# A change to a kernel

A Trainium2 kernel in raw Bass. Each change is traced through the code before it is run; then its result is given, and at the end why.

## The inputs

From the reference program:

~~~python
D_MODEL = 1024
BATCH = 1
SEQ = 512
DEPTH = 1
DEC_BATCH = 8
DEC_SEQ = 8
PAST_LEN = 1024
PAGE_SIZE = 128
C_CONV = 512
CONV_K = 31
N_HEADS = 8
N_KV = 2
HEAD_DIM = 64
HPG = N_HEADS // N_KV
CMP_BLOCK = 32
CMP_STRIDE = 16
CMP_RATIO = CMP_BLOCK // CMP_STRIDE
SEL_BLOCK = 64
N_SEL = 16
WINDOW = 512
Q_BLOCK = 128
ROPE_THETA = 10000.0
FORCE_BONUS = 1000.0
NEG_INF = -1e30
N_GROUPS = 4
EXP_PER_GROUP = 8
N_EXPERTS = N_GROUPS * EXP_PER_GROUP
TOP_K_IN_GROUP = 2
D_EXPERT = 128
EPS = 1e-6
KV_W = N_KV * HEAD_DIM
IN_SPLITS = (2 * C_CONV, N_HEADS * HEAD_DIM, KV_W, KV_W, KV_W, KV_W, KV_W, KV_W, 3 * N_HEADS, 2 * D_MODEL)
IN_COLS = sum(IN_SPLITS)
kernel_name = 'hybrid_conformer_nsa_hmoe_step'
~~~

The reference program's inputs, by name, type and shape:

~~~text
x_prompt: float32 [1, 512, 1024]
x_sample: float32 [8, 8, 1024]
cache_k_cmp: float32 [1, 80, 128, 2, 64]
cache_v_cmp: float32 [1, 80, 128, 2, 64]
cache_k_sel: float32 [1, 80, 128, 2, 64]
cache_v_sel: float32 [1, 80, 128, 2, 64]
state_k_win: float32 [1, 8, 512, 2, 64]
state_v_win: float32 [1, 8, 512, 2, 64]
state_conv: float32 [1, 8, 30, 512]
page_table: int32 [8, 8]
g_mix: float32 [1, 1024]
w_in: float32 [1, 1024, 4376]
w_dw: float32 [1, 31, 512]
b_dw: float32 [1, 512]
conv_norm_g: float32 [1, 512]
conv_norm_b: float32 [1, 512]
w_conv_out: float32 [1, 512, 1024]
w_ck1: float32 [1, 32, 64, 64]
b_ck1: float32 [1, 64]
w_ck2: float32 [1, 64, 64]
w_cv1: float32 [1, 32, 64, 64]
b_cv1: float32 [1, 64]
w_cv2: float32 [1, 64, 64]
w_nsa_out: float32 [1, 512, 1024]
w_o: float32 [1, 1024, 1024]
g_ffn: float32 [1, 1024]
w_rg: float32 [1, 1024, 4]
b_rg: float32 [1, 4]
w_re: float32 [1, 1024, 32]
b_re: float32 [1, 32]
w_gate: float32 [1, 32, 1024, 128]
w_up: float32 [1, 32, 1024, 128]
w_down: float32 [1, 32, 128, 1024]
g_final: float32 [1024]
~~~

## The kernel

This version passes the check below. Parts that the changes do not touch are left out, as marked.

~~~python
from contextlib import ExitStack
import numpy as np
import concourse.bass as bass
from concourse import mybir
F32 = mybir.dt.float32
BF16 = mybir.dt.bfloat16
I32 = mybir.dt.int32
U16 = mybir.dt.uint16
ALU = mybir.AluOpType
ACT = mybir.ActivationFunctionType
AX = mybir.AxisListType
P = 128
D = 1024
KD = D // P
SEQ, DB, DS = 512, 8, 8
NS_TOK = DB * DS
T = SEQ + NS_TOK
NT = (T + P - 1) // P
TS = [min(P, T - P * i) for i in range(NT)]
QT = SEQ // P
C = 512
CC = C // P
TAPS = 31
PAD = TAPS - 1
HD = 64
# ... lines 26 to 33 left out
WB = WIN // P
# ... lines 35 to 46 left out
EPS = 1e-6
NEG = -1e30
U0, Q0, KV0, NG0, MG0, NCOL = 0, 1024, 1536, 2304, 2328, 4376
KVN = MG0 - KV0
# ... lines 51 to 57 stand in the diff
          ("raw", 1, 2), ("raw", 1, 3), ("q", 2), ("raw", 1, 4), ("raw", 1, 5), ("rope", 1), ("raw", 1, 6), ("raw", 1, 7), ("own", 1), ("rope", 2),
          ("w1", 1), ("w1own", 1), ("q", 3), ("w2", 1), "w2own", ("rope", 3)]
J_ATT = len(ORDER)
ORDER += [("keys", 0, 0), ("keys", 0, 1)] + mg_jobs(0, 4) + ["mean"] + mg_jobs(4, 8) + [("keys", 0, 2)] + mg_jobs(8, 10) + ["var"] + mg_jobs(10, 24)
ORDER += [("small", 0), ("mg", 24), ("pcn", 0), ("mg", 25), ("imp", 0), ("mg", 26), ("head", 0), ("mg", 27)]
for p in range(DB // 2):
    more = p + 1 < DB // 2
    ORDER += [("sel", p)] + [("turn", p - 1)] * (p > 0) + [("keys", p + 1, n) for n in (2, 0, 1)] * more + [("small", p + 1)] * more + [("mg", 28 + p)]
    ORDER += [("pt", p), ("pt2", p)] + [("pcn", p + 1)] * more + [("out", p)] + [("imp", p + 1), ("head", p + 1)] * more
ORDER += [("turn", DB // 2 - 1)]
assert len(set(ORDER)) == len(ORDER)
JOB = {name: n for n, name in enumerate(ORDER)}
HOMES = {"sel": 0, "pt": 0, "small": 1, "pt2": 1, "imp": 1, "pcn": 2, "head": 2, "out": 3, "turn": 3}
PLACE, USED = [], [0] * SLOTS
for n, name in enumerate(ORDER):
# ... lines 73 to 77 left out
LATER = [USED[s] - len(range(s, len(ORDER), SLOTS)) for s in range(SLOTS)]
def home_of(j):
    return PLACE[j] if j < len(ORDER) else (j % SLOTS, j // SLOTS + LATER[j % SLOTS])
J_OUT = len(ORDER)
# ... lines 82 to 96 left out
def build(nc, a):
    o = a["outs"]
    with ExitStack() as ctx:
        def sem(name):
            return ctx.enter_context(nc.semaphore(name))
# ... lines 102 to 104 left out
        def slot(j):
            return ps[:, home_of(j)[0], :]
# ... lines 107 to 118 left out
        def claim(pe, j, it=None, per=0, after=()):
            wants = [want(x, it, per, 1) for x in after]
            if home_of(j)[1]:
                wants.append(want(j, it, per, 0))
            highest(pe, emptied, wants)
        def take(eng, *jobs, it=None, per=0):
            highest(eng, filled, [want(j, it, per, 1) for j in jobs])
        def result_of(eng, *jobs, it=None, per=0):
            highest(eng, emptied, [want(j, it, per, 1) for j in jobs])
        def fill(ins, j):
            ins.then_inc(filled[home_of(j)[0]], 1)
        def give(ins, j):
            ins.then_inc(emptied[home_of(j)[0]], 1)
# ... lines 132 to 135 left out
            def do(self, ins):
                self.n += 1
                ins.then_inc(self.s, 1)
                self.sync()
# ... lines 140 to 152 left out
        h = sb("h", [P, NT, D])
        xT = sb("xT", [P, KD, T])
        mgT = sb("mgT", [P, 2 * KD, T])
        keep1 = sb("keep1", [P, NT * KVN + NT * 2 * P])
# ... lines 157 to 162 left out
        ident = sb("ident", [P, P])
# ... lines 164 to 172 left out
        gmix = sb("gmix", [P, KD])
# ... lines 174 to 182 left out
        pmod = sb("pmod", [P, 4])
        ss = sb("ss", [P, 3, 8])
        rs = sb("rs", [P, 3, 8])
        mhalf = sb("mhalf", [P, 8])
# ... lines 187 to 212 left out
        wdw = cut(4000, CC, TAPS, base=k3)
# ... lines 214 to 216 left out
        kv = cut(0, NT, KVN, base=k1)
        rot = cut(NT * KVN, NT, 2, P, base=k1)
# ... lines 219 to 221 left out
        xs = cut(0, NT, D)
        wkv = cut(0, KD, KVN, base=mg_flat)
# ... lines 224 to 227 left out
        anew = cut(11648, CC, NS_TOK)
        wdr = cut(11904, C, parts=TAPS)
        cst = cut(12416, 2, C)
# ... lines 231 to 244 left out
        Pc = [cut(3584 + 256 * s, QT * NKV, STR_P) for s in range(2)]
# ... lines 246 to 269 left out
        wco = cut(0, CC, D, base=k1)
        wno = [cut(1024 * c, D, base=k2) for c in range(3)] + [cut(12700, D)]
        gfin = cut(3072, D, base=k2)
        mt = cut(11072, 2, T)
        wo = cut(0, KD, D)
        xs2 = cut(0, NT, D, base=k1)
# ... lines 276 to 287 left out
        ye = [cut(1024 * s, D, base=cv_flat) for s in range(2)]
        sil = [cut(2048 + P * s, P, base=cv_flat) for s in range(2)]
        xe = [cut(1024 * s, D, base=k2) for s in range(3)] + [cut(0, D, base=oT_flat)]
        hid = [cut(13312 + P * s, P) for s in range(2)]
        hidT = [cut(13568 + P * s, P) for s in range(2)]
        got = [cut(0, NT, D, base=k1), cut(0, NT, D)]
# ... lines 294 to 300 left out
        xT_flat = xT[:, :, :].rearrange("p a b -> p (a b)")
# ... lines 302 to 304 left out
        WU = D
        gu_homes = [(k3, 0), (k3, 2), (None, 10), (None, 0), (None, 2), (None, 5), (xT_flat, 0), (k1, 0), (k1, 2)]
        dn_homes = [(None, 8), (None, 9), (None, 12), (oT_flat, 1), (None, 4), (None, 7), (xT_flat, 2), (xT_flat, 3), (k1, 4)]
        HOMES_W = len(gu_homes)
        wgu = [cut(WU * n, 2, KD, P, base=b) for b, n in gu_homes]
        wdn = [cut(WU * n, D, base=b) for b, n in dn_homes]
# ... lines 311 to 317 stand in the diff
        s_xs = sem("s_xs")
        s_dve = sem("s_dve")
        s_act = sem("s_act")
# ... lines 321 to 409 left out
        w_in_v = a["w_in"][0].rearrange("(k p) n -> p k n", p=P)
# ... lines 411 to 433 left out
        idx_loads = [(pidx[n * 64:(n + 1) * 64, r:r + 1], pt[2 * r + n, :].unsqueeze(1).to_broadcast([NPG, 8]).unsqueeze(2)) for n in range(2) for r in range(DB // 2)]
        quad_pt = pt.rearrange("b (h p) -> p (b h)", h=2)
        idx_loads += [(pidx[n * 32:(n + 1) * 32, DB // 2:], quad_pt[n:n + 1, :].to_broadcast([32, 2 * DB])) for n in range(4)]
        ALL_CONST = 16 * len(consts)
        firsts = [(ident[:, :], a["c_ident"]), (mhalf[:, :], a["c_mhalf"]), (gmix[:, :], a["g_mix"].rearrange("l (k p) -> p (l k)", p=P))]
# ... lines 439 to 464 left out
        cbank, obank = ps[:, 3, 0:512], ps[:, 3, 512:1024]
        cscores = cbank[:, 0:QT * NKV * STR_P].rearrange("p (n k) -> p n k", k=STR_P)
        cstat = [stats[:, 16 * NU + 24 * c:16 * NU + 24 * c + 24].rearrange("p (s n) -> p s n", s=3) for c in range(HPG)]
# ... lines 468 to 477 stand in the diff
                col = U0 + (1 - n % 2) * C + n // 2 * P
                sp.dma_start(wring[n % 4], w_in_v[:, :, col:col + P]).then_inc(s_wring[n % 4], 16)
            def compress_weights(name):
                for r in range(2):
                    sp.dma_start(w1[:, :, r * HD:(r + 1) * HD],
# ... lines 483 to 489 stand in the diff
                glu_weights(n)
            wqv = a["w_in"][0, :, Q0:Q0 + C].rearrange("(k p) (g c e) -> p k g c e", p=P, g=NKV, c=HPG)
            for c in range(HPG):
# ... lines 493 to 497 left out
            def mg_weights(n):
                if n >= 3:
                    take(sp, JOB["mg", 2 * n - 5])
                sp.dma_start(wmg[n % 3], w_in_v[:, :, MG0 + n * P:MG0 + (n + 1) * P]).then_inc(s_wmg[n % 3], 16)
# ... lines 502 to 542 left out
            for i in range(QT):
                sp.dma_start(h[:, i, :], a["x_prompt"][0, i * P:(i + 1) * P, :]).then_inc(s_x, 16)
            sp.dma_start(h[0:NS_TOK, QT, :], a["x_sample"].rearrange("b t d -> (b t) d")).then_inc(s_x, 16)
# ... lines 546 to 552 left out
            def down(x, e=None):
                sp.dma_start(wdn[x % HOMES_W].unsqueeze(1), a["w_down"][0, expert_of(x) if e is None else e].rearrange("e f n -> f e n")).then_inc(s_wd[x % HOMES_W], 16)
            take(sp, J_OUT - 1)
            sp.dma_start(wo, a["w_o"][0].rearrange("(k p) n -> p k n", p=P)).then_inc(s_wo, 16)
            sp.dma_start(gfin, a["g_final"].rearrange("(o n) -> o n", o=1).to_broadcast([P, D])).then_inc(s_gfin, 16)
# ... lines 558 to 564 left out
            sp.dma_start(brow[:, 0:NG], a["b_rg"].to_broadcast([P, NG])).then_inc(s_wr, 16)
            sp.dma_start(brow[:, NG:NR], a["b_re"].to_broadcast([P, NE])).then_inc(s_wr, 16)
            sp.dma_start(tri, a["c_tri"]).then_inc(s_wr, 16)
            sp.dma_start(cidx, a["c_idx"].to_broadcast([P, N_CIDX])).then_inc(s_wr, 16)
# ... lines 569 to 571 left out
            def rows_kept(i):
                sp.wait_ge(s_xs, NT + i + 1)
                sp.dma_start(a["xscratch"][i * P:i * P + TS[i], :], xs2[0:TS[i], i, :]).then_inc(s_scat, 16)
            for i in range(QT):
# ... lines 576 to 581 left out
            for i in range(QT, NT):
# ... lines 583 to 644 left out
            for i in range(NT):
                for n in range(2):
                    sp.dma_start(got[n][0:TS[i], i, :], a["yscratch"][n * T + i * P:n * T + i * P + TS[i], :]).then_inc(s_got[i], 16)
            for i in range(NT):
                sp.wait_ge(s_final, i + 1)
                if i < QT:
                    sp.dma_start(o["y_prompt"][0, i * P:(i + 1) * P, :], h[:, i, :]).then_inc(s_out, 16)
                else:
                    sp.dma_start(o["y_sample"].rearrange("b t d -> (b t) d"), h[0:NS_TOK, i, :]).then_inc(s_out, 16)
# ... lines 654 to 657 left out
            sp.wait_ge(s_moved, 16 * 3)
        def on(t, i):
            return slice(0, TS[i])
        def halves(x):
# ... lines 662 to 671 stand in the diff
                c = slice(i, i + 1)
                st.do(nc.gpsimd.tensor_scalar(rs[:, n, c], ss[:, n, c], 1.0 / D, EPS, ALU.mult, ALU.add))
                nc.gpsimd.tensor_tensor(rs[:, n, c], rs[:, n, c], mhalf[:, c], ALU.pow).then_inc(s_pow, 1)
        def spread(copy, how, j, u):
# ... lines 676 to 688 left out
        def _(pool):
            st = Steps(pool, s_pool)
            nc.gpsimd.memset(ss[:, :, :], 1.0).then_inc(s_pads, 1)
            nc.gpsimd.memset(aP[:, :, 0:PAD], 0.0).then_inc(s_pads, 1)
            nc.gpsimd.memset(pre, 0.0).then_inc(s_pads, 1)
# ... lines 694 to 701 stand in the diff
            for name, st_name in (("k_win_s", "state_k_win"), ("v_win_s", "state_v_win")):
                pool.dma_start(o[name][0, :, 0:WIN - DS].rearrange("b r g d -> b (r g d)"),
                               a[st_name][0, :, DS:WIN].rearrange("b r g d -> b (r g d)")).then_inc(s_moved, 16)
            pool.dma_start(o["conv_s"][0, :, 0:PAD - DS, :], a["state_conv"][0, :, DS:PAD, :]).then_inc(s_moved, 16)
            def rope(i):
                result_of(pool, JOB["kv", i])
                r = on(h, i)
                x = kv[r, i, 2 * P:6 * P].rearrange("p (s x) -> p s x", x=2 * P)[:, :, 0:P].rearrange("p s (g h e) -> p s g h e", g=NKV, h=2)
                y = rot[r, i, :, :].rearrange("p s (g h e) -> p s g h e", g=NKV, h=2)
                full = [TS[i], 2, NKV, 32]
                for g in range(NKV):
                    co = cosR[r, i, :].unsqueeze(1).to_broadcast([TS[i], 2, 32])
                    si = sinR[r, i, :].unsqueeze(1).to_broadcast([TS[i], 2, 32])
# ... lines 715 to 720 left out
                    ins = nc.gpsimd.tensor_tensor(y[:, :, g, 1, :], t0, t1, ALU.add)
# ... lines 722 to 726 left out
                rope(i)
            pool.wait_ge(s_idx, 16 * len(idx_loads))
            nc.gpsimd.tensor_scalar(gidx[:, 0:DB // 2], pidx[:, 0:DB // 2], float(PAGE // 16), pmod[:, 0:1], ALU.mult, ALU.add)
            st.do(nc.gpsimd.tensor_scalar(gidx[:, DB // 2:], pidx[:, DB // 2:], float(PAGE // 4), pmod[:, 1:2], ALU.mult, ALU.add))
# ... lines 731 to 737 stand in the diff
                rope(i)
            def new_inputs(c):
                result_of(pool, JOB["ga", c])
                nc.gpsimd.tensor_copy(aS[:, c, :, PAD:], anew[:, c, :].rearrange("p (b t) -> p b t", t=DS)).then_inc(s_anew, 1)
            pool.wait_ge(s_rope, NT)
            pool.dma_start(tok(o["k_sel_p"]), rot[:, 0:QT, 0, :]).then_inc(s_kvout, 16)
            pool.dma_start(tok(o["v_sel_p"]), kv[:, 0:QT, 3 * P:4 * P]).then_inc(s_kvout, 16)
            pool.dma_start(tok(o["k_win_p"]), rot[:, 0:QT, 1, :]).then_inc(s_kvout, 16)
            pool.dma_start(tok(o["v_win_p"]), kv[:, 0:QT, 5 * P:6 * P]).then_inc(s_kvout, 16)
            S64 = slice(0, NS_TOK)
            for name, src in (("k_cmp_s", kv[S64, QT, 0:P]), ("v_cmp_s", kv[S64, QT, P:2 * P]),
                              ("k_sel_s", rot[S64, QT, 0, :]), ("v_sel_s", kv[S64, QT, 3 * P:4 * P])):
                pool.dma_start(rows(o[name]), src).then_inc(s_kvout, 16)
            for b in range(DB):
                rb = slice(b * DS, (b + 1) * DS)
                pool.dma_start(o["k_win_s"][0, b, WIN - DS:WIN].rearrange("t g d -> t (g d)"), rot[rb, QT, 1, :]).then_inc(s_kvout, 16)
                pool.dma_start(o["v_win_s"][0, b, WIN - DS:WIN].rearrange("t g d -> t (g d)"), kv[rb, QT, 5 * P:6 * P]).then_inc(s_kvout, 16)
# ... lines 755 to 761 left out
            pool.dma_start(a["gscratch"], gates[S64, QT, :]).then_inc(s_gsw, 16)
            pool.wait_ge(s_gsw, 16)
            for b in range(DB):
                src = a["gscratch"][b * DS:(b + 1) * DS, :].rearrange("t (h r) -> h t r", r=3)
                pool.dma_start(gS[(b % 2) * 64:(b % 2) * 64 + 64, b // 2, :], src).then_inc(s_gs, 16)
# ... lines 767 to 778 left out
            result_of(pool, JOB["cso"])
# ... lines 780 to 797 left out
            def queries_of(pair):
                y, z = qbd[pair % 2], kdyn[pair % 2]
                for s in range(2):
                    for g in range(NKV):
                        src = qs[:, s, :, pair * 2 * DS:(pair + 1) * 2 * DS].rearrange("p c (b t) -> p b c t", b=2)
                        dst = y[:, s, :, g * HPG * DS:(g + 1) * HPG * DS].rearrange("p b (c t) -> p b c t", t=DS)
                        nc.gpsimd.tensor_scalar(dst, src, pmod[:, 2 + g:3 + g], None, ALU.mult).then_inc(s_qbd, 1)
# ... lines 805 to 833 left out
            scales_by_tile(pool, st, 1)
# ... lines 835 to 840 left out
            def rows_out(p):
                result_of(pool, J_MOE + 4 * p + 2, J_MOE + 4 * p + 3)
# ... lines 843 to 859 left out
            scales_by_tile(pool, st, 2)
        @block.scalar
        def _(act):
# ... lines 863 to 876 stand in the diff
            for i in range(NT):
                j = JOB["kv", i]
                take(act, j)
                if i < QT:
                    give(nc.scalar.activation(kv[:, i, :], slot(j)[:, 0:KVN], ACT.Copy), j)
                else:
                    half = KVN // 2
                    nc.scalar.activation(kv[0:NS_TOK, i, 0:half], slot(j)[0:NS_TOK, 0:half], ACT.Copy)
                    give(nc.scalar.activation(kv[0:NS_TOK, i, half:], slot(j)[NS_TOK:P, 512:512 + half], ACT.Copy), j)
                if i == QT - 1:
                    result_of(act, j)
                    act.dma_start(tok(o["k_cmp_p"]), kv[:, 0:QT, 0:P]).then_inc(s_kcout, 16)
                    act.dma_start(tok(o["v_cmp_p"]), kv[:, 0:QT, P:2 * P]).then_inc(s_kcout, 16)
            result_of(act, JOB["kv", QT])
            for i in range(NT):
                nc.scalar.activation(gates[on(kv, i), i, :], kv[on(kv, i), i, 6 * P:KVN], ACT.Sigmoid).then_inc(s_gates, 1)
            def gate_sigmoid(c):
                j = JOB["gs", c]
                take(act, j)
                if c >= 2:
                    result_of(act, JOB["ga", c - 2])
                give(nc.scalar.activation(halves(sg[c % 2]), tokens(j), ACT.Sigmoid), j)
            def spread_raw(n, *us):
                for u in us:
                    j = JOB["raw", n, u]
                    take(act, j)
                    give(spread(nc.scalar.activation, (ACT.Copy,), j, u), j)
            def spread_raw_own(n):
                j = JOB["own", n]
                take(act, j)
                give(spread_own(nc.scalar.activation, (ACT.Copy,), j), j)
            def upper_halves(n):
                j = JOB["w1", n]
                take(act, j)
                nc.scalar.activation(upper[:, :, 0:STR_S], slot(j)[HD:P, :].rearrange("p (g n) -> p g n", g=NKV), ACT.Copy).then_inc(s_upper, 1)
                j = JOB["w1own", n]
                take(act, j)
                nc.scalar.activation(upper[:, :, STR_S:STR], slot(j)[HD:P, 0:2 * STR_P].rearrange("p (g n) -> p g n", g=NKV), ACT.Copy).then_inc(s_upper, 1)
            def compress_silu(n):
                result_of(act, JOB["w1", n], JOB["w1own", n])
                nc.scalar.activation(upper, pre, ACT.Silu).then_inc(s_silu, 1)
            def queries(c):
                j = JOB["q", c]
                take(act, j)
                nc.scalar.activation(halves(qT[:, c, :]), tokens(j), ACT.Copy, scale=HD ** -0.5)
                give(nc.scalar.activation(qs[:, 0, c, :], tokens(j)[:, 1, T // 2 - NS_TOK:], ACT.Copy, scale=HD ** -0.5), j)
# ... lines 923 to 932 left out
            nc.scalar.activation(cso[0:PAD, 0, :], slot(j)[0:PAD, 0:C], ACT.Copy)
            give(nc.scalar.activation(cso[0:NS_TOK, 1, :], slot(j)[0:NS_TOK, C:2 * C], ACT.Copy), j)
# ... lines 935 to 948 left out
            give(nc.scalar.activation(vcS[:, :, :].rearrange("p b n -> p (b n)"), slot(j)[0:HD, :], ACT.Copy), j)
            def merge_gate(n, src):
                half = T // 2
                return nc.scalar.activation(mgT[:, n // 2, (n % 2) * half:(n % 2 + 1) * half], src[:, 0:half], ACT.Sigmoid)
# ... lines 953 to 971 left out
            def cmp_turned(c):
# ... lines 973 to 975 left out
                nc.scalar.activation(PcT, cbank[0:2 * STR_P, :], ACT.Copy).then_inc(s_cpt, 1)
            def probs_turned(u):
# ... lines 978 to 981 left out
                nc.scalar.activation(x.prob_t[:, 1, 0:x.width], turned[1][:, 0:x.width], ACT.Copy).then_inc(s_pt[1], 1)
            def heads_out(c):
                act.wait_ge(s_pv, (c + 1) * PER_C)
                nc.scalar.activation(oT[:, c, 0:SEQ], obank, ACT.Copy).then_inc(s_oT, 1)
# ... lines 986 to 1013 left out
            def cmp_turned(pair):
                j = JOB["pcn", pair]
                take(act, j)
                give(nc.scalar.activation(pcT[0:NCS, :], slot(j)[0:NCS, 0:P], ACT.Copy), j)
# ... lines 1018 to 1021 left out
            give(nc.scalar.activation(halves(rstd), tokens(j), ACT.Copy), j)
# ... lines 1023 to 1032 left out
            give(nc.scalar.activation(halves(rstd), tokens(j), ACT.Copy), j)
# ... lines 1034 to 1037 left out
            for c in range(CC):
                act.wait_ge(s_cn, c + 1)
                nc.scalar.activation(cv[:, c, :], cv[:, c, :], ACT.Silu, scale=cng[:, c:c + 1], bias=cnb[:, c:c + 1]).then_inc(s_silc, 1)
# ... lines 1041 to 1045 left out
            def sample_pair(pair):
# ... lines 1047 to 1061 left out
                nc.scalar.activation(PTs[:, 8:12, :].rearrange("p a b -> p (a b)"), slot(j)[:, 0:512], ACT.Copy)
                nc.scalar.activation(PTn[0:DS, 0:2, :].rearrange("p a b -> p (a b)"), slot(j)[0:DS, 512:768], ACT.Copy)
                give(nc.scalar.activation(PTn[0:NCS, 2, :], slot(j)[0:NCS, 768:896], ACT.Copy), j)
# ... lines 1065 to 1068 left out
            for i in range(NT):
                result_of(act, JOB["wo", i])
                nc.scalar.activation(xs2[on(h, i), i, :], h[on(h, i), i, :], ACT.Square, accum_out=ss[on(h, i), 1, i:i + 1]).then_inc(s_sq, 1)
# ... lines 1072 to 1075 left out
            def activate(p):
                j = J_MOE + 4 * p
                take(act, j + 1)
                if p >= 2:
                    result_of(act, j - 7)
                nc.scalar.activation(sil[p % 2], slot(j + 1)[:, 0:F], ACT.Silu).then_inc(s_sil, 1)
            def results(p):
# ... lines 1083 to 1085 left out
                for half in range(2):
                    take(act, j + 2 + half)
                    give(nc.scalar.activation(ye[p % 2][:, half * 512:(half + 1) * 512], slot(j + 2 + half)[:, 0:512], ACT.Copy), j + 2 + half)
# ... lines 1089 to 1099 left out
            for i in range(NT):
                act.wait_ge(s_hy, i + 1)
                nc.scalar.activation(got[0][on(h, i), i, :], h[on(h, i), i, :], ACT.Square, accum_out=ss[on(h, i), 2, i:i + 1]).then_inc(s_sq, 1)
        @block.vector
# ... lines 1104 to 1117 stand in the diff
                result_of(dve, JOB["gs", c])
                half = T // 2
                V.tensor_tensor(aP[:, c, PAD:PAD + half], tokens(j)[:, 0, :], sg[c % 2][:, 0:half], ALU.mult)
                V.tensor_tensor(aP[:, c, PAD + half:], tokens(j)[:, 1, 0:SEQ - half], sg[c % 2][:, half:SEQ], ALU.mult)
# ... lines 1122 to 1126 left out
            def tap(c, k):
                if k == 0:
                    result_of(dve, JOB["ga", c])
                    V.tensor_scalar(cv[:, c, 0:SEQ], aP[:, c, 0:SEQ], wdw[:, c, 0:1], bdw[:, c:c + 1], ALU.mult, ALU.add).then_inc(s_tap[c], 1)
                else:
                    dve.wait_ge(s_tap[c], k)
                    V.scalar_tensor_tensor(cv[:, c, 0:SEQ], aP[:, c, k:k + SEQ], wdw[:, c, k:k + 1], cv[:, c, 0:SEQ], ALU.mult, ALU.add).then_inc(s_tap[c], 1)
# ... lines 1134 to 1144 left out
            def conv_sample(t0, t1):
                if t0 == 0:
                    dve.wait_ge(s_anew, CC)
                    result_of(dve, JOB["ga", CC - 2], JOB["ga", CC - 1])
                weights = wdw[:, :, :].unsqueeze(2).to_broadcast([P, CC, DB, TAPS])
# ... lines 1150 to 1160 left out
            def compress_pre(n):
# ... lines 1162 to 1165 left out
                for g in range(NKV):
                    lo = slot(j)[0:HD, g * 512:(g + 1) * 512].rearrange("p (b n) -> p b n", b=DB)
                    last = V.scalar_tensor_tensor(pre[:, g, 0:STR_S].rearrange("p (b n) -> p b n", b=DB)[:, :, 0:NCS], lo[:, :, 0:NCS], b1[:, n:n + 1],
# ... lines 1169 to 1177 left out
            def rotated(c):
                j = JOB["rope", c]
                result_of(dve, JOB["q", c])
# ... lines 1181 to 1183 left out
                result_of(dve, j)
                V.tensor_tensor(qrot[:, c, :], qtmp[:, 0, 0:SEQ], qtmp[:, 1, 0:SEQ], ALU.add).then_inc(s_qrot, 1)
                st.do(V.tensor_tensor(qs[:, 1, c, :], qtmp[:, 0, SEQ:T], qtmp[:, 1, SEQ:T], ALU.add))
            j = JOB["cst"]
# ... lines 1188 to 1192 left out
            j = JOB["wdw"]
            take(dve, j)
            give(V.tensor_copy(wdw[:, :, :].rearrange("p c k -> p (c k)"), slot(j)[:, 0:CC * TAPS]), j)
            dve.wait_ge(s_const, ALL_CONST)
# ... lines 1197 to 1200 left out
            result_of(dve, JOB["cst"], JOB["wdw"])
# ... lines 1202 to 1310 left out
            def drop_least(pair):
# ... lines 1312 to 1314 left out
                result_of(dve, j)
# ... lines 1316 to 1320 left out
            def selected_maxima(pair):
                j, x, v = JOB["sel", pair], imp[pair % 2], sv[pair % 2]
                take(dve, j)
                for hf in range(2):
                    sl = slot(j)[:, hf * 512:(hf + 1) * 512].rearrange("p (r b n) -> p r b n", r=4, n=16)
                    dropped = x[:, 4, hf * 8:(hf + 1) * 8].unsqueeze(1).unsqueeze(3).to_broadcast([P, 4, 8, 16])
                    ins = V.tensor_tensor(sl, sl, dropped, ALU.add)
# ... lines 1328 to 1331 left out
            def scaled(pair):
# ... lines 1333 to 1339 left out
                for lo, hi, c in ((0, PAST, 1), (PAST, PAST + WIN, 2), (CMP0 - 2 * DS, CMP0 - DS, 1), (CMP0 - DS, CMP0, 2), (CMP0, PW, 0)):
                    V.tensor_scalar(x[:, lo:hi], x[:, lo:hi], v[:, 32 + c:33 + c], None, ALU.mult).then_inc(s_scaled, 1)
            def turned_out(pair):
# ... lines 1343 to 1345 left out
                for g in range(NKV):
                    r = slice(g * HD, (g + 1) * HD)
                    src = slot(j)[r, 0:P].rearrange("p (b x) -> p b x", b=2)[:, :, g * 32:(g + 1) * 32].rearrange("p b (c t) -> p b c t", t=DS)
                    last = V.tensor_copy(oT[r, :, at:at + 2 * DS].rearrange("p c (b t) -> p b c t", t=DS), src)
# ... lines 1350 to 1352 left out
            result_of(dve, j)
            for c in range(CC):
                V.tensor_tensor(cv[:, c, :], cv[:, c, :], rstd, ALU.subtract).then_inc(s_xc, 1)
            result_of(dve, JOB["var"])
            V.tensor_scalar(rstd, rstd, EPS, None, ALU.add).then_inc(s_eps, 1)
# ... lines 1358 to 1394 left out
            for m in range(KD):
# ... lines 1396 to 1400 left out
                take(dve, j + 1)
                give(V.tensor_tensor(halves(mt[:, 1, :]), tokens(j + 1), halves(mgT[:, KD + m, :]), ALU.mult), j + 1)
                result_of(dve, j)
# ... lines 1404 to 1413 stand in the diff
                if i < QT:
                    give(V.tensor_tensor(h[:, i, :], h[:, i, :], slot(j), ALU.add), j)
                else:
                    V.tensor_tensor(h[0:NS_TOK, i, 0:512], h[0:NS_TOK, i, 0:512], slot(j)[0:NS_TOK, 0:512], ALU.add)
                    give(V.tensor_tensor(h[0:NS_TOK, i, 512:], h[0:NS_TOK, i, 512:], slot(j)[NS_TOK:P, 512:], ALU.add), j)
            def normed_turned(i):
                j, n = JOB["n2", i], TS[i]
                take(dve, j)
                g = gffn[:, :].unsqueeze(2).to_broadcast([P, KD, n])
                give(V.tensor_tensor(xT[:, :, i * P:i * P + n], slot(j).rearrange("p (k c) -> p k c", c=P)[:, :, 0:n], g, ALU.mult), j)
# ... lines 1424 to 1456 left out
            result_of(dve, JOB["lg", NT - 1])
            lgG, lgE = lg[:, :, 0:NG], lg[:, :, NG:NR].rearrange("p t (g e) -> p t g e", g=NG)
            v3 = lambda n, w: rt[:, n, 0:NT * w].rearrange("p (t w) -> p t w", w=w)
            wide = lambda x, w: x.to_broadcast([P, NT, w])
            def first_best(best, eq, x, w, idx, out):
                st.do(V.tensor_reduce(best[:, :, 0], x, AX.X, ALU.max))
                st.do(V.tensor_tensor(eq, x, wide(best, w), ALU.is_equal))
                ib = idx.unsqueeze(1).to_broadcast([P, NT, w])
# ... lines 1465 to 1471 left out
            st.do(V.tensor_tensor(pick, lgE, gsel.unsqueeze(3).to_broadcast([P, NT, NG, EPG]), ALU.mult))
# ... lines 1473 to 1486 left out
            for oh, out in ((oh1, first), (oh2, second)):
                st.do(V.tensor_tensor(by_e(out), gsel.unsqueeze(3).to_broadcast([P, NT, NG, EPG]),
                                      oh.unsqueeze(2).to_broadcast([P, NT, NG, EPG]), ALU.mult))
# ... lines 1490 to 1494 left out
            result_of(dve, J_POS)
# ... lines 1496 to 1504 left out
            st.do(V.tensor_tensor(over, total.unsqueeze(2).to_broadcast([P, NE, MAX_OVER]), limits.unsqueeze(1).to_broadcast([P, NE, MAX_OVER]), ALU.is_gt))
# ... lines 1506 to 1508 left out
            src = 0
            for step in (1, 2, 4, 8, 16):
                st.do(V.tensor_tensor(run[1 - src][:, 16:16 + NE], run[src][:, 16:16 + NE], run[src][:, 16 - step:16 - step + NE], ALU.add))
                src = 1 - src
            ends = run[src][:, 16:16 + NE]
# ... lines 1514 to 1521 left out
            st.do(V.tensor_tensor(prod.rearrange("p (c x) -> p c x", c=2), both.rearrange("p (c x) -> p c x", c=2),
                                  before.unsqueeze(1).to_broadcast([P, 2, NT * NE]), ALU.mult))
            st.do(V.tensor_reduce(at, prod_t, AX.X, ALU.add))
            for out, by_expert in ((row, e_row), (jump, shift)):
                st.do(V.tensor_tensor(prod_t, both.rearrange("p (t e) -> p t e", e=NE), by_expert.unsqueeze(1).to_broadcast([P, 2 * NT, NE]), ALU.mult))
# ... lines 1527 to 1531 left out
            wide_at = lambda x, w: x.unsqueeze(2).to_broadcast([P, 2 * NT, w])
            st.do(V.memset(passed[:, :, NBLK:], 0.0))
            st.do(V.tensor_tensor(passed[:, :, 0:NBLK], wide_at(slot_at, NBLK), edges.unsqueeze(1).to_broadcast([P, 2 * NT, NBLK]), ALU.is_ge))
            st.do(V.tensor_reduce(block_no, passed[:, :, 0:NBLK], AX.X, ALU.add))
            st.do(V.scalar_tensor_tensor(block_no, block_no, -float(BR), slot_at, ALU.mult, ALU.add))
            V.tensor_tensor(in_row, rows64.unsqueeze(1).to_broadcast([P, 2 * NT, BR]), wide_at(block_no, BR), ALU.is_equal).then_inc(s_onehot, 1)
# ... lines 1538 to 1540 left out
            st.do(V.tensor_tensor(owner, ends.unsqueeze(1).to_broadcast([P, N_OVER, NE]), blocks.unsqueeze(2).to_broadcast([P, N_OVER, NE]), ALU.is_le))
# ... lines 1542 to 1547 left out
            result_of(dve, J_INV)
# ... lines 1549 to 1554 left out
            def put_rows(p):
                j = J_MOE + 4 * p
                take(dve, *([j, j - 7] if p >= 2 else [j]))
                g = gffn2[:, :].unsqueeze(2).to_broadcast([P, KD, P])
# ... lines 1559 to 1577 left out
            experts(0, NUSUAL)
            dve.wait_ge(s_eid, 2)
            more = more_blocks(dve)
            with dve.If(more < NE):
# ... lines 1582 to 1588 stand in the diff
                r = on(h, i)
                dve.wait_ge(s_got[i], 32)
                st.do(V.scalar_tensor_tensor(h[r, i, :], got[0][r, i, :], rt[r, 15, i:i + 1], h[r, i, :], ALU.mult, ALU.add))
                V.scalar_tensor_tensor(h[r, i, :], got[1][r, i, :], rt[r, 16, i:i + 1], h[r, i, :], ALU.mult, ALU.add).then_inc(s_hy, 1)
                if i:
                    final(i - 1)
            final(NT - 1)
        @block.tensor
# ... lines 1597 to 1609 stand in the diff
                    for k in range(n_k):
# ... lines 1611 to 1627 stand in the diff
                    for k in range(KD):
                        for b in range(2):
# ... lines 1630 to 1635 stand in the diff
            for c in range(CC):
                for half in range(2):
                    at = (c // 2) * 512 + (c % 2) * 240 + half * 120
                    last = tr(slot(j)[:, at:at + 120], cst[0:120, half, c * P:(c + 1) * P], ident[0:120, 0:120])
            fill(last, j)
            j = JOB["wdw"]
            claim(pe, j)
            for c in range(CC):
                last = tr(slot(j)[:, c * TAPS:(c + 1) * TAPS], wdr[:, c * P:(c + 1) * P], ident[0:TAPS, 0:TAPS])
            fill(last, j)
            def glu(name, c):
                n = 2 * c + ("gs", "ga").index(name)
                pe.wait_ge(s_wring[n % 4], 16 * (n // 4 + 1))
                project(JOB[name, c], lambda k: wring[n % 4][:, k, :], xT, KD)
            def keys_turned(s):
                j = JOB["kt", s]
                claim(pe, j)
                pe.wait_ge(s_rope, NT)
                for i in range(NT):
                    last = tr(slot(j)[:, i * P:i * P + TS[i]], rot[on(h, i), i, s, :], ident[on(h, i), on(h, i)])
                fill(last, j)
            def raw_turned(n, *us):
                for u in us:
# ... lines 1659 to 1662 left out
                    claim(pe, j)
                    for k in range(KD):
                        last = tr(slot(j)[:, k * P:(k + 1) * P], raw[r % 2][:, (u % 2) * KD + k, :], ident[:, :])
                    fill(last, j)
            def own_turned(n):
                j = JOB["own", n]
                src = (raw[0], raw_own)[n]
                pe.wait_ge(*((s_raw[0], 48) if n == 0 else (s_own, 16)))
                claim(pe, j)
                for k in range(16):
                    last = tr(slot(j)[:, k * STR_P:(k + 1) * STR_P], src[0:STR_P, k, :], ident[0:STR_P, 0:STR_P])
                fill(last, j)
            def compress_first(n):
                j = JOB["w1", n]
                pe.wait_ge(s_w1, 32 * (n + 1))
                result_of(pe, *[JOB["raw", n, u] for u in range(4, DB)], JOB["own", n])
                claim(pe, j)
# ... lines 1680 to 1682 left out
                fill(last, j)
                j = JOB["w1own", n]
                claim(pe, j)
# ... lines 1686 to 1688 left out
                fill(last, j)
            def queries(c):
                pe.wait_ge(s_wq[c], 32)
                project(JOB["q", c], lambda k: wq[c][:, k, :], xT, KD)
            def rotated(c):
                j = JOB["rope", c]
                result_of(pe, JOB["q", c])
                claim(pe, j)
                for b in range(2):
                    last = mm(tokens(j)[:, b, :], perm[:, :], halves(qT[:, c, :])[:, b, :], start=True, stop=True)
                fill(last, j)
# ... lines 1700 to 1717 left out
            claim(pe, j)
            for c in range(CC):
                result_of(pe, JOB["ga", c])
            for c in range(CC):
                tr(slot(j)[0:PAD, c * P:(c + 1) * P], aP[:, c, SEQ:SEQ + PAD], ident[:, :])
                last = tr(slot(j)[0:NS_TOK, C + c * P:C + (c + 1) * P], anew[:, c, :], ident[:, :])
            fill(last, j)
            own_turned(0)
            pe.wait_ge(s_const, ALL_CONST)
# ... lines 1727 to 1732 left out
            claim(pe, j)
# ... lines 1734 to 1850 left out
            def keys(pair, *ns):
                for n in ns:
# ... lines 1853 to 1855 left out
                    for p in range(NPG):
                        src = kraw[n][:, p, :] if n < 2 else kwraw[:, p // WB, p % WB, :]
# ... lines 1858 to 1999 left out
            def normed_turned(i):
                j, n = JOB["n2", i], TS[i]
                pe.wait_ge(s_xs, NT + i + 1)
# ... lines 2003 to 2056 left out
            def hidden(p):
                pe.wait_ge(s_hid, p + 1)
                tr(slot(J_MOE + 4 * p + 1)[:, 512:512 + P], hid[p % 2], ident[:, :]).then_inc(s_hidT, 1)
# ... lines 2060 to 2138 left out
def kernel(**inputs):
# ... lines 2140 to 2148 left out
    args["gscratch"] = nc.dram_tensor("gscratch", (NS_TOK, 3 * NH), F32).ap()
# ... lines 2150 to 2153 left out
~~~

## The check

Each version is built for the chip and then run in the instruction-level simulator with its race detector on. The run must end, and the outputs must be finite and agree with the reference within bounds. A version can fail by a data race, a semaphore race, a deadlock, NaN or inf, wrong values, a read of memory that it has not written, or a refusal by the build. The simulator fills memory that was never written with NaN and refuses most reads of bytes that still belong to an earlier tile.

## Change 1, to the kernel above

~~~diff
--- before.py
+++ after.py
@@ -51,7 +51,7 @@
 SLOTS = 4
 def mg_jobs(n0, n1):
     return [("mg", n) for n in range(n0, n1)]
-ORDER = [("norm", k) for k in range(KD)] + [("kv", i) for i in range(NT)] + ["cst", "wdw"]
+ORDER = [("norm", 0), ("norm", 1), ("kv", 0), ("norm", 2), ("norm", 3), ("kv", 1), ("norm", 4), ("kv", 2), ("kv", 3), ("kv", 4), "cst", "wdw"]
 ORDER += [("gs", 0), ("ga", 0), ("raw", 0, 0), ("kt", 0), ("gs", 1), ("raw", 0, 1), ("ga", 1), ("raw", 0, 2), ("kt", 1),
           ("gs", 2), ("raw", 0, 3), ("ga", 2), ("raw", 0, 4), ("gs", 3), ("raw", 0, 5), ("ga", 3), ("raw", 0, 6), ("raw", 0, 7), "cso"]
 ORDER += [("own", 0), ("q", 0), ("w1", 0), ("w1own", 0), ("raw", 1, 0), ("raw", 1, 1), ("q", 1), ("w2", 0), ("rope", 0),
@@ -311,7 +311,8 @@
         s_first = sem("s_first")
         s_const = sem("s_const")
         s_x = sem("s_x")
-        s_wkv = sem("s_wkv")
+        s_x_tile = [sem(f"s_x_tile{i}") for i in range(NT)]
+        s_wkv = [sem(f"s_wkv{n}") for n in range(KD // 2)]
         s_wring = [sem(f"s_wring{s}") for s in range(4)]
         s_sq = sem("s_sq")
         s_pow = sem("s_pow")
@@ -468,10 +469,9 @@
         @block.sync
         def _(sp):
             for i in range(QT):
-                sp.dma_start(h[:, i, :], a["x_prompt"][0, i * P:(i + 1) * P, :]).then_inc(s_x, 16)
-            sp.dma_start(h[0:NS_TOK, QT, :], a["x_sample"].rearrange("b t d -> (b t) d")).then_inc(s_x, 16)
-            sp.wait_ge(s_x, 16 * NT)
-            sp.dma_start(wkv, w_in_v[:, :, KV0:KV0 + KVN]).then_inc(s_wkv, 16)
+                sp.dma_start(h[:, i, :], a["x_prompt"][0, i * P:(i + 1) * P, :]).then_inc(s_x_tile[i], 16)
+                sp.dma_start(wkv[:, 2 * i:2 * i + 2, :], w_in_v[:, 2 * i:2 * i + 2, KV0:KV0 + KVN]).then_inc(s_wkv[i], 16)
+            sp.dma_start(h[0:NS_TOK, QT, :], a["x_sample"].rearrange("b t d -> (b t) d")).then_inc(s_x_tile[QT], 16)
             sp.dma_start(wdr, a["w_dw"][0]).then_inc(s_cst, 16)
             sp.dma_start(cst[0:120, :, :], a["state_conv"][0].rearrange("(a b) k c -> (b k) a c", a=2)).then_inc(s_cst, 16)
             def glu_weights(n):
@@ -483,7 +483,7 @@
                                  a[name][0, r * 16:(r + 1) * 16].rearrange("(j q) d e -> (q d) j e", q=2)).then_inc(s_w1, 16)
             for n in range(4):
                 glu_weights(n)
-            take(sp, JOB["norm", KD - 1])
+            take(sp, JOB["norm", NT - 1])
             compress_weights("w_ck1")
             for n in range(4, 2 * CC):
                 take(sp, JOB[("gs", "ga")[n % 2], n // 2 - 2])
@@ -662,10 +662,6 @@
             return x.rearrange("p (b n) -> p b n", b=2)
         def tokens(j):
             return halves(slot(j))[:, :, 0:T // 2]
-        def scales(pool, st, n):
-            pool.wait_ge(s_sq, NT * (n + 1))
-            st.do(nc.gpsimd.tensor_scalar(rs[:, n, 0:NT], ss[:, n, 0:NT], 1.0 / D, EPS, ALU.mult, ALU.add))
-            nc.gpsimd.tensor_tensor(rs[:, n, 0:NT], rs[:, n, 0:NT], mhalf[:, 0:NT], ALU.pow).then_inc(s_pow, 1)
         def scales_by_tile(pool, st, n):
             for i in range(NT):
                 pool.wait_ge(s_sq, NT * n + i + 1)
@@ -694,8 +690,9 @@
             nc.gpsimd.memset(kcB[:, :], 0.0).then_inc(s_pads, 1)
             nc.gpsimd.memset(vcB[:, :], 0.0).then_inc(s_pads, 1)
             pool.wait_ge(s_first, 16 * len(firsts))
-            scales(pool, st, 0)
-            pool.wait_ge(s_const, ALL_CONST)
+            scales_by_tile(pool, st, 0)
+            for n in range(KD // 2):
+                pool.wait_ge(s_wkv[n], 16)
             for dst, src in idx_loads:
                 with nc.allow_non_contiguous_dma(reason="a few words"):
                     pool.dma_start(dst, src).then_inc(s_idx, 16)
@@ -731,7 +728,7 @@
             def strides(n, r):
                 pool.indirect_dma_start(raw[r % 2].rearrange("p a b -> p (a b)"), None, strides_of[("cache_k_cmp", "cache_v_cmp")[n]],
                                         bass.IndirectOffsetOnAxis(ap=gidx[:, r:r + 1], axis=0)).then_inc(s_raw[r % 2], 16)
-            take(pool, JOB["norm", KD - 1])
+            take(pool, JOB["norm", NT - 1])
             strides(0, 0)
             strides(0, 1)
             for i in range(2, NT):
@@ -863,14 +860,10 @@
             for dst, src in firsts:
                 with nc.allow_non_contiguous_dma(reason="small vectors, once"):
                     act.dma_start(dst, src).then_inc(s_first, 16)
-            act.wait_ge(s_x, 16 * NT)
             act.wait_ge(s_pads, 1)
             for i in range(NT):
+                act.wait_ge(s_x_tile[i], 16)
                 nc.scalar.activation(xs[on(xs, i), i, :], h[on(h, i), i, :], ACT.Square, accum_out=ss[on(ss, i), 0, i:i + 1]).then_inc(s_sq, 1)
-            for k in range(1, KD, 2):
-                j = JOB["norm", k]
-                take(act, j)
-                give(nc.scalar.activation(xT[:, k, :], slot(j)[:, 0:T], ACT.Copy, scale=gmix[:, k:k + 1]), j)
             for dst, src in consts:
                 with nc.allow_non_contiguous_dma(reason="small vectors, once"):
                     act.dma_start(dst, src).then_inc(s_const, 16)
@@ -1104,14 +1097,24 @@
         def _(dve):
             st = Steps(dve, s_dve)
             V = nc.vector
-            dve.wait_ge(s_pow, 1)
-            for i in range(NT):
+            def row_scaled(i):
+                dve.wait_ge(s_pow, i + 1)
                 r = on(h, i)
                 V.tensor_scalar(xs[r, i, :], h[r, i, :], rs[r, 0, i:i + 1], None, ALU.mult).then_inc(s_xs, 1)
-            for k in range(0, KD, 2):
-                j = JOB["norm", k]
+            def row_turned(i):
+                j, n = JOB["norm", i], TS[i]
                 take(dve, j)
-                give(V.tensor_scalar(xT[:, k, :], slot(j)[:, 0:T], gmix[:, k:k + 1], None, ALU.mult), j)
+                g = gmix[:, :].unsqueeze(2).to_broadcast([P, KD, n])
+                give(V.tensor_tensor(xT[:, :, i * P:i * P + n], slot(j).rearrange("p (k c) -> p k c", c=P)[:, :, 0:n], g, ALU.mult), j)
+            row_scaled(0)
+            row_scaled(1)
+            row_turned(0)
+            row_scaled(2)
+            row_turned(1)
+            row_scaled(3)
+            row_scaled(4)
+            for i in (2, 3, 4):
+                row_turned(i)
             def gated(c):
                 j = JOB["ga", c]
                 take(dve, j)
@@ -1404,10 +1407,10 @@
                 result_of(dve, j + 1)
                 V.tensor_tensor(xT[:, m, :], mt[:, 0, :], mt[:, 1, :], ALU.add).then_inc(s_merged, 1)
             def scaled(i):
-                dve.wait_ge(s_pow, 1 + i + 1)
+                dve.wait_ge(s_pow, NT + i + 1)
                 r = on(h, i)
                 V.tensor_scalar(xs2[r, i, :], h[r, i, :], rs[r, 1, i:i + 1], None, ALU.mult).then_inc(s_xs, 1)
-            dve.wait_ge(s_x, 16 * 2 * NT)
+            dve.wait_ge(s_x, 16 * NT)
             def merged_out(i):
                 j = JOB["wo", i]
                 take(dve, j)
@@ -1582,7 +1585,7 @@
                 experts(NUSUAL, NPAIR)
             dve.wait_ge(s_gfin, 16)
             def final(i):
-                dve.wait_ge(s_pow, 1 + NT + i + 1)
+                dve.wait_ge(s_pow, 2 * NT + i + 1)
                 r = on(h, i)
                 V.scalar_tensor_tensor(h[r, i, :], h[r, i, :], rs[r, 2, i:i + 1], gfin[r, :], ALU.mult, ALU.mult).then_inc(s_final, 1)
             for i in range(NT):
@@ -1597,13 +1600,6 @@
         def _(pe):
             mm = nc.tensor.matmul
             tr = nc.tensor.transpose
-            def norm_transposes(j0, src):
-                for k in range(KD):
-                    claim(pe, j0 + k)
-                    for i in range(NT):
-                        n = TS[i]
-                        last = tr(slot(j0 + k)[:, i * P:i * P + n], src[0:n, i, k * P:(k + 1) * P], ident[0:n, 0:n])
-                    fill(last, j0 + k)
             def project(j, weights, x, n_k):
                 claim(pe, j)
                 for b in range(2):
@@ -1611,17 +1607,22 @@
                         last = mm(tokens(j)[:, b, :], weights(k), halves(x[:, k, :])[:, b, :], start=k == 0, stop=k == n_k - 1)
                 fill(last, j)
             pe.wait_ge(s_first, 16 * len(firsts))
-            pe.wait_ge(s_xs, NT)
-            norm_transposes(JOB["norm", 0], xs)
-            for k in range(KD - 4, KD):
-                result_of(pe, JOB["norm", k])
-            pe.wait_ge(s_wkv, 16)
-            for i in range(NT):
+            def row_turned(i):
+                j, n = JOB["norm", i], TS[i]
+                pe.wait_ge(s_xs, i + 1)
+                claim(pe, j)
+                for k in range(KD):
+                    last = tr(slot(j)[:, k * P:k * P + n], xs[0:n, i, k * P:(k + 1) * P], ident[0:n, 0:n])
+                fill(last, j)
+            def keys_values(i):
                 j = JOB["kv", i]
+                result_of(pe, JOB["norm", i])
                 claim(pe, j)
                 if i < QT:
                     for lo, hi in ((0, 512), (512, KVN)):
                         for k in range(KD):
+                            if i == 0 and lo == 0 and k % 2 == 0:
+                                pe.wait_ge(s_wkv[k // 2], 16)
                             last = mm(slot(j)[:, lo:hi], xT[:, k, i * P:(i + 1) * P], wkv[:, k, lo:hi], start=k == 0, stop=k == KD - 1)
                 else:
                     half = KVN // 2
@@ -1630,6 +1631,15 @@
                             last = mm(slot(j)[b * NS_TOK:(b + 1) * NS_TOK, b * 512:b * 512 + half], xT[:, k, SEQ:T], wkv[:, k, b * half:(b + 1) * half],
                                       start=k == 0, stop=k == KD - 1)
                 fill(last, j)
+            row_turned(0)
+            row_turned(1)
+            keys_values(0)
+            row_turned(2)
+            row_turned(3)
+            keys_values(1)
+            row_turned(4)
+            for i in (2, 3, 4):
+                keys_values(i)
             j = JOB["cst"]
             pe.wait_ge(s_cst, 32)
             claim(pe, j)
~~~

### Trace

1. The diff in order.
   - ORDER: eight norm jobs become five, interleaved with the five kv jobs.
   - Semaphores: `s_x_tile[0..4]` is new, and `s_wkv` becomes a list of four.
   - sync: x tile i and wkv rows 2i:2i+2 alternate, and the wait on `s_x` goes. `take(sp, JOB["norm", NT - 1])` replaces norm 7.
   - `scales` goes, and scales 0 use `scales_by_tile`.
   - Pool: `pool.wait_ge(s_const, ALL_CONST)` gives way to four `s_wkv` waits, and a norm take changes.
   - Scalar: per-tile x waits replace one wait, and the norm evacuations go, so the consts DMAs issue earlier.
   - Vector: `row_scaled` and `row_turned` by tile, new `s_pow` constants, and `s_x` at 16*NT.
   - Tensor: `row_turned`, `keys_values`, and a new issue order.

2. PE order against ORDER. PE runs norm0, norm1, kv0, norm2, norm3, kv1, norm4, kv2, kv3, kv4, the same as ORDER. The lines that form PLACE are left out. No early job appears in HOMES, and a round robin gives slots 0,1,2,3,0,1,2,3,0,1. Slot 0 then holds norm0, norm3, kv3; slot 1 norm1, kv1, kv4; slot 2 kv0, norm4. PE claims each next use against `emptied`, so increments from DVE and ACT on one slot are ordered by the claims.

3. Can the three queues lock?
   - DVE runs scaled 0, scaled 1, turned 0, scaled 2, turned 1, scaled 3, scaled 4, turned 2, 3, 4.
   - PE's norm0 needs `s_xs` 1, norm1 needs 2, and kv0 needs norm0 emptied, which DVE gives third.
   - norm3 needs `s_xs` 4 and slot 0 free; DVE reaches scaled 3 after turned 1, which needs only PE's second job.
   - norm4 needs slot 2 emptied by ACT's kv0 copy, which depends on PE's third job. DVE's turned 4 is last, and kv2 and kv3 need only norm2 and norm3.
   - No cycle appears.

4. Norm tile shapes. A transpose writes `slot(j)[:, k * P:k * P + n]` for k 0..7, so k 0..3 fill one bank and k 4..7 the next. For tile 4, n = 64, and DVE reads `[:, :, 0:n]`, exactly the written columns. The output goes to xT columns 512:576. The DVE instruction has one PSUM input and the broadcast gmix from SBUF, within the Trainium skill's limit of one PSUM tensor input.

5. Is gmix loaded before DVE reads it? `firsts` includes gmix and mhalf. Pool waits `s_first` before `scales_by_tile`, and DVE's `s_pow` wait follows that, so completion reaches DVE. ident is covered by PE's own `s_first` wait.

6. x, xs and ss. ACT waits `s_x_tile[i]` at 16, one DMA per semaphore, then writes Square into xs[i]. Pool waits `s_sq` i+1, and DVE waits `s_pow` i+1 before it overwrites xs[i] and reads h. The removed global wait has no other consumer in the printed early code. The `ss` memset is the first Pool instruction and carries the first `s_pads` increment; ACT waits for it.

7. Counts. `s_pow` gains 5 per pass: 1..5, 6..10, 11..15. The second pass waits NT+i+1 and the third 2*NT+i+1. On `s_x` the only printed increments left are the second load of h, 16*5 in all, matching `s_x, 16 * NT`. `s_xs` still makes 5 and then NT+i+1.

8. wkv. For i = 0, lo = 0, PE waits at k = 0, 2, 4, 6 on entries 0..3, 16 each. The second half and the later tiles follow in PE's queue after all four waits. KV columns are 2328-1536 = 792, split 512 and 280, each within a bank.

9. Reuse of scratch after `take(sp, JOB["norm", NT - 1])`. norm4 is the second use of slot 2, and its fill follows all five transposes on PE. The Trainium skill's TensorE page states that MATMULs complete in program order, so every xs read is over. Pool's take before `strides` has the same cover.

10. xT for the projections after kv. Each `keys_values(i)` has `result_of(pe, JOB["norm", i])`; i = 0..4 covers all columns before `glu`. The check closes.

11. The removed Pool wait: which Pool reads stood behind `s_const`? In the old order it preceded idx_loads and everything after, including `rope`, which reads `cosR[r, i, :]` and `sinR[r, i, :]`, and `gidx ... pmod[:, 0:1]`. The printed `firsts` list holds only ident, mhalf and gmix, so those tables are not covered by `s_first`. The constants are issued by `act.dma_start(dst, src).then_inc(s_const, 16)`. The body of `consts` is left out, but no printed load on another queue names these tables, and it is the constant list of the kernel.

12. Can another wait carry that completion to Pool? `rope(0)` waits `result_of(pool, JOB["kv", 0])`, an ACT copy issued after the consts DMAs. That orders their issue only. The Trainium skill's DMA page makes the full increment of 16 the sign that data has landed, and nothing on ACT waits for it. PE's kv0 waits on `s_first`, `s_xs`, `s_wkv` and slots. `s_wkv` counts other DMAs, and the DMA page says nothing orders DMAs across the 16 engines. `s_idx` covers pidx alone. The explicit `s_const` waits on PE and DVE come after kv, at cso and after wdw, and Pool waits for neither before rope(0).

13. Two short spans near rope (lines 715-720 and 722-726) are left out. A second `s_const` wait there would have been redundant in the old code. On the printed lines, Pool reads the cos and sin tables and pmod with no order against the DMAs that write them.

14. The earlier consts issue: the old one came after ACT's odd norm evacuations, now it follows the Squares. Whether a constant shares bytes with xs cannot be told, since the list is left out. No fault is claimed there.

15. Weighing. The slots, counts, shapes and queue order close. The missing edge is the dropped `s_const` wait: Pool's rope and gidx reads are unordered with the constant loads on every schedule, even where the data would land in time. The detector is expected to report a data race there first. The doubt is the unseen list and the short spans near rope.

Verdict before the run: it fails with a data race (chance of passing: 42 in 100).

### Result

The version read memory that it had not written, or went out of bounds.

~~~text
RuntimeError: Attempt to read data for sbuf tensor pmod (id: 36) accessed memory that's uninitialized
~~~

## Trying a fix

Steps 11 to 13 found this: `pmod`, the tensor in the message, is read by Pool's `gidx` instructions without the dropped `s_const` wait. The repair must order them, and `rope`'s tables, after the constants' full count, so the wait returns ahead of `idx_loads`.

~~~diff
--- before.py
+++ after.py
@@ -694,4 +694,5 @@
             for n in range(KD // 2):
                 pool.wait_ge(s_wkv[n], 16)
+            pool.wait_ge(s_const, ALL_CONST)
             for dst, src in idx_loads:
                 with nc.allow_non_contiguous_dma(reason="a few words"):
~~~

`ALL_CONST` counts every constant load, so `pmod`, `cosR` and `sinR` have landed before Pool reads them. The wait cannot lock the queues: ACT issues the constants after its Squares, which need only the x tiles and the first `s_pads` increment. Pool has already finished the first scales by then. What remains is a second fault hidden behind this one, in the left-out slot placement or in buffers that share bytes; the printed counts argue against it. Chance of passing: 85 in 100.

The patched version passed the check.

The run confirms that the missing `s_const` wait was the fault; the patched version was not run on a chip. The patch cures it. It gives up an overlap: the index loads and the three `s_moved` copies, which read no constant, wait too. By the printed lines, just ahead of `def rope(i)` would also do. That `ALL_CONST` "counts every constant load" is false: `ident`, `mhalf` and `gmix` count on `s_first`. That it covers `cosR` and `sinR` rests on the left-out `consts` list.

## Why change 1 failed

The DMA page makes a load's full increment the sign that its data has landed, and says nothing orders DMAs across the 16 engines. Before the change, Pool's own wait for `ALL_CONST` stood ahead of all its printed reads of `pmod`, `cosR` and `sinR`.

A chip would be exposed too: a stale `pmod` would give wrong gather indices (not run on a chip).

The trace in hindsight. Steps 11 to 13 reached the real cause, with `pmod[:, 0:1]` quoted among the unprotected reads. Step 15 went wrong on the class. It said "The detector is expected to report a data race there first", without asking what `pmod` holds before its load.

The check, as stated, fills unwritten memory with NaN and counts a read of unwritten memory as a failure of its own. `pmod` is its own `sb` tensor, and no printed line writes it by compute. If its only write is the unordered load, a read that comes early meets unwritten bytes, and that error appears where the read executes.

Step 15 rightly called the reads unordered "even where the data would land in time", but it did not follow the case in which the data lands late. Step 11 listed `rope` and its tables as well; the message names only `pmod`. The `s_pow` counts and the `s_x` total of step 7 recount correctly, and the patched version passes with them unchanged. The trace named no second fault, and the run showed none.

To carry over. When a change drops a wait on a load's completion semaphore, list every later use of the loaded bytes on that queue, and on any queue that relied on its signals. For each, find something else that orders it after the load has landed, such as another wait for the load's full count that is ordered before it, on its own queue or through a signal from another. If the load is the buffer's first write, expect a read of unwritten memory as well as a race.
